# A change to a kernel

A Trainium2 kernel in Tile. Each change is traced through the code before it is run; then its result is given, and at the end why.

## The inputs

From the reference program:

~~~python
D_MODEL = 1024
BATCH = 1
SEQ = 512
DEPTH = 1
N_META = 16
D_FF = 2816
RET_HEADS = 4
RET_DK = 256
RET_DV = 512
RET_CHUNK = 128
ATT_HEADS = 8
ATT_DH = 128
IDX_HEADS = 8
IDX_DH = 64
TOPK_MAX = 256
DSA_QBLOCK = 32
ROPE_THETA = 10000.0
EPS = 1e-6
RET_QK = RET_HEADS * RET_DK
RET_V = RET_HEADS * RET_DV
ATT_W = ATT_HEADS * ATT_DH
IDX_Q = IDX_HEADS * IDX_DH
IN_SPLITS = (RET_QK, RET_QK, RET_V, RET_V, ATT_W, ATT_W, ATT_W, IDX_Q, IDX_DH, IDX_HEADS, D_MODEL, D_MODEL)
D_IN = sum(IN_SPLITS)
kernel_name = 'hybrid_retention_dsa_macaron'
_drawn_inputs = setup_inputs
def setup_inputs(seed: int = 0) -> dict:
    key = jax.random.key(seed)
    ks = jax.random.split(key, 16)
    f32 = jnp.float32
    def dense(k, fan_in, fan_out):
        return jax.random.normal(k, (DEPTH, fan_in, fan_out), f32) * fan_in ** -0.5
    def gain(k, shape):
        return 1.0 + 0.02 * jax.random.normal(k, shape, f32)
    return {
        'x': jax.random.normal(ks[0], (BATCH, SEQ, D_MODEL), f32),
        'meta_tokens': jax.random.normal(ks[1], (N_META, D_MODEL), f32),
        'ffn1_norm': gain(ks[2], (DEPTH, D_MODEL)),
        'ffn1_w_gate': dense(ks[3], D_MODEL, D_FF),
        'ffn1_w_up': dense(ks[4], D_MODEL, D_FF),
        'ffn1_w_down': dense(ks[5], D_FF, D_MODEL),
        'mix_norm': gain(ks[6], (DEPTH, D_MODEL)),
        'w_in': dense(ks[7], D_MODEL, D_IN),
        'w_ret_out': dense(ks[8], RET_V, D_MODEL),
        'w_att_out': dense(ks[9], ATT_W, D_MODEL),
        'w_mix_out': dense(ks[10], D_MODEL, D_MODEL),
        'ffn2_norm': gain(ks[11], (DEPTH, D_MODEL)),
        'ffn2_w_gate': dense(ks[12], D_MODEL, D_FF),
        'ffn2_w_up': dense(ks[13], D_MODEL, D_FF),
        'ffn2_w_down': dense(ks[14], D_FF, D_MODEL),
        'final_norm': gain(ks[15], (D_MODEL,)),
    }
def setup_inputs(seed=0):
    import zlib
    import numpy as np
    out = dict(_drawn_inputs(seed))
    spreads = {}
    factors = {'ffn1_norm': 5.001, 'mix_norm': 3.563, 'ffn2_norm': 7.467, 'final_norm': 2.86}
    for name, (base, spread) in spreads.items():
        noise = np.random.default_rng([zlib.crc32(name.encode()), seed]).standard_normal(out[name].shape)
        drawn = base * np.exp(spread * noise) if base else spread * noise
        out[name] = __import__('jax').numpy.asarray(drawn.astype(out[name].dtype))
    for name, factor in factors.items():
        out[name] = (out[name] * factor).astype(out[name].dtype)
    return out
~~~

## The kernel

This version passes the check below. Parts that the changes do not touch are left out, as marked.

~~~python
import math
from contextlib import ExitStack
import numpy as np
import concourse.bass as bass
import concourse.tile as tile
from concourse import mybir
from concourse.masks import make_identity
from concourse._compat import with_exitstack
F32 = mybir.dt.float32
F32R = mybir.dt.float32r
AF = mybir.ActivationFunctionType
ALU = mybir.AluOpType
PSUM = bass.MemoryType.PSUM
DRAM = bass.MemoryType.DRAM
P = 128
D = 1024
KD = D // P
S = 512
NM = 16
T = S + NM
TX = 576
WPAD = 64
# ... lines 23 to 40 left out
KQ = [0, 112, 240, 256, 496]
UB = 240
# ... lines 43 to 68 left out
def kernel_body(ctx: ExitStack, tc: tile.TileContext, x, meta, g1, wg1, wu1, wd1, gm,
# ... lines 70 to 77 left out
    def pool(name, bufs=1, space=None, side=None):
# ... lines 79 to 81 left out
        return tc.tile_pool(name=name, bufs=bufs, reuse_waits="tile", **kw)
    cpool = ctx.enter_context(tc.tile_pool(name="cpool", bufs=1))
    xpool = ctx.enter_context(tc.tile_pool(name="xpool", bufs=1))
    wpool = ctx.enter_context(tc.tile_pool(name="wpool", bufs=2))
    dpool = ctx.enter_context(tc.tile_pool(name="dpool", bufs=1, space=DRAM))
# ... lines 87 to 95 left out
    def split(src, hi, lo, eng=nc.vector):
        nc.scalar.activation(hi, src, AF.Copy)
        eng.tensor_tensor(lo, src, hi.bitcast(F32), ALU.subtract)
    def split_gain(src, gain, hi, lo):
        ins = nc.scalar.activation(hi, src, AF.Identity, scale=gain)
        nc.vector.scalar_tensor_tensor(lo, src, gain, hi.bitcast(F32), ALU.mult, ALU.subtract)
        return ins
    w_at = [8]
    def load_w(src, nk, n):
        raw = wpool.tile([P, 2048], F32, tag="raw", name="raw", bufs=2)
# ... lines 106 to 108 left out
    def split_w(v, eng=nc.vector):
        nk, n = v.shape[1], v.shape[2]
        hi = wpool.tile([P, 1024 + WPAD], F32R, tag="whi", name="whi", bufs=3)[:, w_at[0] :]
        lo = wpool.tile([P, 1024 + WPAD], F32R, tag="wlo", name="wlo", bufs=3)[:, w_at[0] :]
        hv = hi[:, : nk * n].rearrange("p (k c) -> p k c", k=nk)
        lv = lo[:, : nk * n].rearrange("p (k c) -> p k c", k=nk)
        split(v, hv, lv, eng)
        return hv, lv
    def mm3(outs, w, xs, nk, first=True, last=True, onto=False, between=()):
        wh, wl = w
        for k in range(nk):
# ... lines 120 to 123 left out
            for i, (a, b) in enumerate(((wh, xh), (wh, xl), (wl, xh))):
                for o, sl in outs:
                    nc.tensor.matmul(o, a[:, k, :], b[:, sl], start=first and k == 0 and i == 0,
# ... lines 127 to 143 left out
    def new_x(k, at=0):
# ... lines 145 to 157 left out
    def tmp():
        if tp.get("make"):
            return tp["make"]()
        return tp["pool"].tile([P, T], F32, tag="tmp", name="tmp", bufs=tp["bufs"])
    def folded(ssum, f, t, n=S):
# ... lines 163 to 165 left out
        nc.vector.tensor_tensor(ssum[up, :n], ssum[up, :n], t[up], ALU.add)
# ... lines 167 to 180 left out
    def rstd_of(col, n, dim, dst, sp, psum, tail, apart=False):
        nb = -(-n // P)
        ms = sp.tile([P, 5], F32, tag="ms", name="ms", bufs=2)
        nc.vector.tensor_scalar(ms[:, :nb], col[:, :nb], 1.0 / dim, EPS, ALU.mult, ALU.add)
# ... lines 185 to 216 left out
    def add_square(h, ssum, first, tpool, n=T, bufs=2, eng=nc.gpsimd):
        if first:
            nc.scalar.activation(ssum[:, :n], h, AF.Square)
        else:
            sq = tpool.tile([P, wide(n)], F32, tag="sq", name="sq", bufs=bufs)
            nc.scalar.activation(sq[:, :n], h, AF.Square)
            eng.tensor_tensor(ssum[:, :n], ssum[:, :n], sq[:, :n], ALU.add)
# ... lines 224 to 238 left out
    nc.gpsimd.memset(xlast, 0.0)
    def new_ident2(p):
        tp["ident2"] = p.tile([P, P // 2], F32, tag="ident2", name="ident2")
        nc.gpsimd.tensor_tensor(tp["ident2"], ident[:, : P // 2], ident[:, P // 2 :], ALU.add)
    def in_two(src, hi, lo):
# ... lines 244 to 280 stand in the diff
        def __init__(self, n, width, wg, wu):
            self.n, self.th, self.width, self.wg, self.wu = n, n // 2, width, wg, wu
            self.one, self.two = slice(0, n // 2), slice(n // 2, n)
            self.hid, self.xn, self.ts, self.behind = {}, [], {}, []
        def wsum(self):
            return self.sums.tile([P, 4 * self.n], F32, tag="wsum", name="wsum", bufs=2)
        def room(self, name):
            return self.rooms.tile([P, 4, self.th], F32, tag=name, name=name, bufs=2)
# ... lines 289 to 297 left out
        def hidden(self, f, src, which=(0, 1)):
# ... lines 299 to 305 left out
            return in_two(src, *(hid[f, 2] if len(which) == 2 else hid[f + which[0]]))
        def spare(self, c, name):
            return self.hidp.tile([P, 2, self.width], F32, tag=f"h{c}2", name=name)[:, :, : self.n]
        def gate_of(self, src, t, norm):
            nc.vector.tensor_tensor(t, src, norm, ALU.mult)
            nc.scalar.activation(t, t, AF.Silu)
            nc.vector.tensor_tensor(t, t, norm, ALU.mult)
            return t
# ... lines 314 to 318 left out
        def new_scaled(self):
            self.xn.append(self.wsum().rearrange("p (k t) -> p k t", k=4))
# ... lines 321 to 325 left out
        def add_t(self, n, a, b):
            self.ts[n] = self.room(("g", "st")[n % 2 == 0])
            nc.vector.tensor_tensor(self.ts[n], a, b, ALU.subtract)
        def split_t(self, n):
            split(self.ts[n], *self.tsum(n))
# ... lines 331 to 333 left out
        def moving(self, name):
# ... lines 335 to 337 left out
            k0, sl = {"B11": (0, self.one), "B21": (4, self.one), "B22": (4, self.two)}[name]
            return lambda k: tuple(t[:, sl] for t in xs(k + k0))
# ... lines 340 to 343 left out
        def seven(self, src_w, f, take, soon=False):
            d, th = {}, self.th
            c1, c2 = slice(0, P), slice(P, 2 * P)
            def product(ps, w, j, name, first):
                mm3([(ps[:, :th], slice(0, th))], [t[:, j : j + 4, :] for t in w], self.moving(name), 4, first, True, not first)
            def copy(name, ps):
                d[name] = self.rooms.tile([P, th], F32, tag=name, name=name, bufs=2)
                nc.scalar.activation(d[name], ps[:, :th], AF.Copy)
            def pre1():
                d["raw"] = load_w(src_w[:, f * P : (f + 2) * P], KD, 2 * P)
            def pre2():
                raw = d["raw"]
                s = d["s"] = self.wsum()[:, : 16 * P].rearrange("p (a k c) -> p a k c", a=4, k=4)
                nc.vector.tensor_tensor(s[:, 1], raw[:, :4, c2], raw[:, 4:, c2], ALU.add)
# ... lines 358 to 362 left out
            def run1(w, lower):
                d["X"], d["Z"], d["Y"] = (self.bank(f"psq{c}") for c in "XZY")
                product(d["X"], w, 0, "B11", True)
                copy("p1", d["X"])
                lower()
                product(d["Z"], w, 4, "B21", True)
                take(0, d["Z"], d["p1"])
                self.catch_up()
            def run2(w, lower):
                product(d["X"], w, 0, "T2", False)
                copy("u2", d["X"])
                lower()
                product(d["Y"], w, 4, "T1", True)
                copy("p5", d["Y"])
            def run3(w, lower):
                product(d["X"], w, 0, "T3", False)
                take(3, d["X"], d["p5"])
                lower()
                self.next_sum4()
                product(d["Y"], w, 4, "B22", False)
                take(1, d["Y"], d["u2"])
            def run4(w, lower):
                product(d["X"], w, 0, "T4", False)
                if not soon:
                    lower()
                take(2, d["X"], None)
# ... lines 389 to 394 left out
        def pair_steps(self, f, soon):
            d, th = {}, self.th
            def take_gate(i, ps, other):
                if i == 0:
                    d["g"], d["st"] = self.room("g"), self.room("st")
                g, st = d["g"], d["st"]
                if other is not None:
                    nc.vector.tensor_tensor(g[:, i], ps[:, :th], other, ALU.add)
# ... lines 403 to 408 left out
            def take_up(i, ps, other):
                if i == 0:
                    d["u"] = self.room("g")
                u, st = d["u"], d["st"]
                tiles = u.rearrange("p (a b) t -> p a (b t)", a=2)
                if other is not None:
                    nc.vector.tensor_tensor(u[:, i], ps[:, :th], other, ALU.add)
# ... lines 416 to 437 left out
    if True:
# ... lines 439 to 465 left out
        half = (slice(0, D // 2), slice(D // 2, D))
        xt = [st_pool.tile([n, D], F32, tag=f"xt{b}", name=f"xt{b}") for b, (_, n) in enumerate(bounds)]
# ... lines 468 to 477 left out
        first_raw = [wpool.tile([P, 2048], F32, tag="raw", name="raw", bufs=2)[:, : KD * P]
                     .rearrange("p (k c) -> p k c", k=KD) for _ in range(2)]
        lo, hi = slice(0, 4), slice(4, 8)
        for cs, ks in zip(half, (lo, hi)):
# ... lines 482 to 485 left out
        for b in range(2, 5):
            load_x(b, slice(0, D))
# ... lines 488 to 514 left out
        def new_w():
            return [wpool.tile([P, 1024 + WPAD], F32R, tag=n, name=n, bufs=3)[:, w_at[0] : w_at[0] + 1024]
                    .rearrange("p (k c) -> p k c", k=KD) for n in ("whi", "wlo")]
# ... lines 518 to 533 left out
        junk = st_pool.tile([P, D], F32, tag="junk", name="junk")
        with tc.manual_schedule(engines={mybir.EngineType.PE, mybir.EngineType.Activation, mybir.EngineType.DVE}):
# ... lines 536 to 544 left out
            first = [turned(0, (0, 2)), turned(0, (1, 3))]
            taken(first[0], 0)
            taken(first[1], 0)
            weights(0, lo)
# ... lines 549 to 551 left out
            first += [turned(0, (4, 6)), turned(0, (5, 7))]
            gate_part(0, 0, (0, 1), (2,))
            taken(first[0], 1)
            taken(first[1], 1)
            gate_part(0, 0, (2,))
            gate_part(0, 0, (3,))
            weights(0, hi)
            keep_busy(2)
            taken(first[2], 0)
            taken(first[3], 0)
# ... lines 562 to 564 left out
            kept(first[0], True)
            for k in range(6):
                gate_part(1, 0, (k,), (0, 1))
            taken(first[2], 1)
            taken(first[3], 1)
            kept(first[1], True)
# ... lines 571 to 575 left out
            kept(first[2], False)
            taken(second[0], 0)
            kept(second[0], False)
            kept(first[3], True)
# ... lines 580 to 633 left out
        with tc.manual_schedule(engines=BUSY):
# ... lines 635 to 648 left out
            ts = s1.spare("h", "t")
# ... lines 650 to 667 left out
            ts = s1.spare("h", "t")
# ... lines 669 to 679 left out
        def down(f0, nf, taken_by):
            raws = {}
            steps = []
            for c in range(KD):
# ... lines 684 to 688 left out
                def run(w, lower, c=c):
# ... lines 690 to 707 left out
        steps = down(0, 4, keep_sums)
# ... lines 709 to 717 left out
        first, second = slice(0, 2 * P), slice(2 * P, 4 * P)
# ... lines 719 to 728 left out
        def room(name):
# ... lines 730 to 736 left out
        loads = {0: 2, 2: 2, 4: 1, 5: 2, 7: 2}
# ... lines 738 to 755 left out
        ts = {}
# ... lines 757 to 767 left out
        def early_step(i):
# ... lines 769 to 773 left out
            def run(w, lower):
# ... lines 775 to 858 left out
        class Values:
# ... lines 860 to 909 left out
            def steps(self, nxt, beside):
# ... lines 911 to 913 left out
                def step(i):
# ... lines 915 to 919 left out
                    def run(w, lower):
# ... lines 921 to 925 left out
                            d["Z"] = [sm_tile("psvZ") for _ in range(2)]
# ... lines 927 to 942 left out
                                nc.vector.tensor_tensor(r, d["Z"][t].rearrange("p (c d) -> p c d", c=4), r, ALU.add)
# ... lines 944 to 960 left out
        def gate_step(c0, i):
# ... lines 962 to 964 left out
            def run(w, lower):
# ... lines 966 to 978 left out
        pipe = steps_through(steps)
# ... lines 980 to 1017 left out
    w_at[0] = 0
# ... lines 1019 to 1024 left out
    def rope_swap(ps, cos, sin, half, n, eng=nc.gpsimd):
        a, b = tmp(), tmp()
        av, bv = a[:, :n], b[:, :n]
        for r in range(0, P, 2 * half):
            lo, hi = slice(r, r + half), slice(r + half, r + 2 * half)
# ... lines 1030 to 1080 left out
    def split_values(raw, parts, apart=False):
        src, (hi, lo) = raw[:, 2:4], (p[:, 2:4, :] for p in parts)
        split(raw[:, :2], *(p[:, :2, :] for p in parts))
        nc.scalar.activation(hi, src, AF.Copy)
        late = lambda: nc.vector.tensor_tensor(lo, src, hi.bitcast(F32), ALU.subtract)
# ... lines 1086 to 1097 left out
        at = [32 * i for i in range(1, 3) if order[i] == "h"][0]
        nc.scalar.activation(t[at : at + NM], src, AF.Copy)
        at = 32 * order.index("l")
# ... lines 1101 to 1118 left out
    if True:
# ... lines 1120 to 1130 left out
            heads[0]["raw"] = [rt.tile([P, S], F32, tag="to", name="vraw", bufs=4) for _ in range(4)]
# ... lines 1132 to 1142 left out
        def index_queries(i):
            late = slice(P, S)
# ... lines 1145 to 1206 left out
        def decayed(h):
# ... lines 1208 to 1210 left out
            for kb in range(5):
# ... lines 1212 to 1220 left out
                u0 = UB + NM + KQ[kb] - kb * P
# ... lines 1222 to 1244 left out
            t = rt.tile([P, S], F32, tag="to", name="to", bufs=4)
# ... lines 1246 to 1289 left out
        def tiles(key, src, c0, n, nk=KD, width=P):
# ... lines 1291 to 1301 left out
        def pair():
            next(picks["pairs"], None)
        def proj(name, sl, between, behind):
            def run(w, lower):
# ... lines 1306 to 1317 left out
        def gates_of(h):
# ... lines 1319 to 1348 left out
                    picks["steps"] = select_steps()
# ... lines 1350 to 1365 left out
            if h == 0:
                run0 = runs[0]
                def first(w, lower):
# ... lines 1369 to 1380 left out
        def queries_keys(h):
# ... lines 1382 to 1400 left out
            def k0(ps):
# ... lines 1402 to 1415 left out
            return (steps_of(tiles(("rq", h), w_in, OFF_RQ + h * DK, 2), [proj("psrq", REAL, ((5, pair),) if h == 1 else (), q0), proj("psrq", REAL, (), q1)])
                    + steps_of(tiles(("rk", h), w_in, OFF_RK + h * DK, 2), [proj("psrk", None, (), k0), proj("psrk", None, inside, k1)]))
        def outputs(h, beside):
            def step(i):
                def run(w, lower):
                    if h == 0 and i == 0:
                        ixs.close()
                        ap = mx["acc"] = accs.enter_context(pool("acc", 1, side="right"))
                        acc_r.extend(ap.tile([P, S], F32, tag=f"accr{c}", name=f"accr{c}") for c in range(KD))
# ... lines 1425 to 1435 left out
                    for j in range(2):
# ... lines 1437 to 1445 left out
                        else:
                            TT(a, ps, a, ALU.add)
# ... lines 1448 to 1450 left out
                return run
# ... lines 1452 to 1488 left out
        with tc.manual_schedule(engines=BUSY):
            for _ in range(4):
                next(pipe)
# ... lines 1492 to 1518 left out
        with tc.manual_schedule(engines=BUSY):
            for _ in pipe:
# ... lines 1521 to 1523 left out
        raw = vr["raw"]
# ... lines 1525 to 1542 left out
    with pool("ao") as ao:
        vo = [ao.tile([P, AH, S], F32R, tag=f"vo{i}", name="vo") for i in range(2)]
        ao_parts = [(vo[0][:, c, :], vo[1][:, c, :]) for c in range(AH)]
        with pool("at") as at:
# ... lines 1547 to 1556 left out
            land = [at.tile([P, S - q0], F32, tag=f"land{kb}", name=f"land{kb}") for kb, q0 in enumerate(Q0)]
            land.append(at.tile([NM, NM], F32, tag="land4", name="land4"))
# ... lines 1559 to 1584 left out
            def score(j, q, k):
# ... lines 1586 to 1598 left out
                nc.vector.tensor_tensor_reduce(s[:, :n], sv, bias[j], 1.0, MARK, ALU.add,
# ... lines 1600 to 1612 left out
            def turn(h):
                for j in (2, 1, 0, 3):
                    m = min(-(-(NM + P * (j + 1)) // 32), 16)
                    nc.vector.transpose(cross[:, :m, j, :], prob[j][:, : 32 * m].rearrange("p (b k) -> p b k", k=32))
                nc.vector.transpose(crosst, prob[3][:, S : S + 32])
                d = pd[h % 2]
                for a in range(4):
                    nc.gpsimd.dma_start(d.rearrange("(b i) a c -> a i b c", i=32)[a],
                                        cross[32 * a : 32 * a + 32].rearrange("p b j c -> p b (j c)"))
                nc.gpsimd.dma_start(land[4], crosst[96 : 96 + NM, NM:])
            def turned(h):
                for kb, q0 in enumerate(Q0):
                    nc.sync.dma_start(land[kb].rearrange("p (a c) -> p a c", a=4),
                                      pd[h % 2, kb * P : (kb + 1) * P, :, q0 // 4 :])
            def turned_parts():
                parts = []
                for kb, q0 in enumerate(Q0):
                    ph, pl = part_tiles(kb, S - q0)
                    split(land[kb], ph, pl)
                    parts.append((ph, pl))
                split_rows(land[4], tp["p"][:, :NM], "hlh")
                return parts
            def weigh_turned(h, parts, v):
# ... lines 1636 to 1645 left out
                split(*(t.rearrange(f"p ({o}) -> p a j c", a=4, j=4) for o, t in zip(("a j c", "j a c", "j a c"), (ps, *ao_parts[h]))))
# ... lines 1647 to 1688 left out
            for h in range(AH):
# ... lines 1690 to 1709 left out
                if h == 1:
                    vrs.close()
                    crp = crs.enter_context(pool("cross", 1, side="right"))
                    cross = crp.tile([P, 16, 4, 32], F32, tag="cross", name="cross")
                    for j in range(3):
                        nc.gpsimd.memset(cross[:, 4 * j + 5 :, j, :], 0.0)
                if 0 < h and more:
                    turn(h)
# ... lines 1718 to 1728 left out
        mgp = mgs.enter_context(pool("mgp", 1, side="right"))
        mg = []
        def mo_raw(c):
            def pre():
                if c % 2 == 0:
# ... lines 1734 to 1740 stand in the diff
            tp.update(pool=ou, bufs=3)
            sa = []
            n_left = ga.at
            while ga.at < ga.n:
                sa.append(gate_a(sm_tile("psga")))
            cols = Cols(w_ao, 0, KD)
            for c in range(KD):
# ... lines 1748 to 1756 left out
                nc.vector.tensor_tensor(t, t, acc_r[c], ALU.add)
                if c > 5:
                    next(pipe)
                    next(pipe)
# ... lines 1761 to 1765 left out
    hTok = [hpool.tile([P, D], F32, tag=f"hTok{b}", name=f"hTok{b}") for b in range(4)]
# ... lines 1767 to 1774 left out
    late, f2 = [], {}
    def catch_up():
        now, late[:] = late[:], []
        for do in now:
            do()
    def to_tokens(c, hc):
        half, j = divmod(c, 4)
        for g in range(2):
            t = hTok[2 * half + g]
            nc.vector.transpose(t.rearrange("p (b j i) -> p b j i", j=4, i=32)[:, :, j, :],
                                hc[:, g * 2 * P : (g + 1) * 2 * P].rearrange("p (b i) -> p b i", i=32))
            if j == 3:
                for a in range(4):
                    nc.gpsimd.dma_start(hx[g * 2 * P : (g + 1) * 2 * P, half, a].rearrange("(b q) e -> q b e", q=32),
# ... lines 1789 to 1791 left out
        where, tag = ((omp, "hc0"), (omp, "hc1"), (bp, "caus"), (bp, "score3"))[c % 4]
        hcs[c] = where.tile([P, S], F32, tag=tag, name="hc")
        nc.gpsimd.dma_start(hcs[c], hd[c])
    hts = dpool.tile([2, 2, 4 * P, 4, 64], F32, name="hts")
# ... lines 1796 to 1803 stand in the diff
            self.order = self.FIRST if self.first else self.LATER
        def load(self, n):
            src, r0 = (wg2, wu2)[int(n[0]) - 1], (int(n[1]) - 1) * 4 * P
            t = self.q[n] = places.tile([P, 4, S], F32, tag=f"w{n}", name=f"w{n}")[:, :, : self.n]
# ... lines 1808 to 1810 left out
        def wsum(self, n, j):
            q = self.q
            if n == 1 and j == 0:
                q["s"] = places.tile([P, 4, S], F32, tag="ws", name="ws")[:, :, : self.n]
            o, a, b, op = {1: ("s", "21", "22", ALU.add), 2: ("11", "s", "11", ALU.subtract),
                           3: ("21", *(("22", "11"), ("11", "21"))[self.first], ALU.subtract), 4: ("12", "12", "11", ALU.subtract)}[n]
            TT(*(q[t][:, j : j + 2] for t in (o, a, b)), op)
        def tokens(self, name, k, t):
            ts = slice(t * P, (t + 1) * P)
            if name[0] == "T" and name != "T1":
                return [p[:, int(name[1]) - 2, k, ts] for p in f2["tt"]]
# ... lines 1822 to 1828 stand in the diff
            t = f2["rooms"].tile([P, 1024], F32, tag=f"r{c}", name=name)
            self.room[c] = t.rearrange("p (t c) -> p t c", t=2)[:, :, : self.n]
            return self.room[c]
        def copy(self, c, name, bank):
            nc.scalar.activation(self.new_room(c, name), self.d[bank], AF.Copy)
        def add(self, c, bank):
            TT(self.room[c], self.d[bank], self.room[c], ALU.add)
        def silu(self, c, half):
            t = self.room[c]
            for i in range(2):
                nc.scalar.activation(t[:, i], t[:, i], AF.Silu, scale=rcol[:, 2 * half + i : 2 * half + i + 1])
# ... lines 1840 to 1864 stand in the diff
        def steps(self, posts):
            def step(i):
                n, name, bank_ = self.order[i // 2]
                j, onto = i % 2 * 2, bank_ in [p[2] for p in self.order[: i // 2]]
                def run(w, lower):
                    if i == 0 and self.first:
# ... lines 1871 to 1874 left out
                    for t in range(2):
# ... lines 1876 to 1878 left out
                                nc.tensor.matmul(ps[:, t], a, b[:, k, :], start=not onto and j + k + m == 0,
                                                 stop=j + k == 3 and m == 2, skip_group_check=onto)
                        if t == 0:
                            lower()
# ... lines 1883 to 1889 stand in the diff
    def enter():
        oms.close()
        mgs.close()
        accs.close()
        sel.close()
        mixps.close()
        f2["ps"] = ctx.enter_context(pool("f2ps", 1, PSUM))
        f2["rooms"] = ctx.enter_context(pool("rooms2", 1))
        f2["h4"] = ctx.enter_context(pool("h4", 1))
        f2["later"] = ExitStack()
        tt = f2["later"].enter_context(pool("tt2", 1))
        f2["tt"] = [tt.tile([P, 3, 4, 2 * P], F32R, tag=f"t{c}", name=f"t{c}") for c in "hl"]
    ts1 = RR[:, :1024].rearrange("p (k t) -> p k t", k=4)
    tsum = {}
    def first_t(k):
# ... lines 1905 to 1911 stand in the diff
            TT(tsum[2], xn[1][:, :, two], ts1, ALU.subtract)
        elif n == 3:
            TT(tsum[3], xn[1][:, :, two], xn[0][:, :, two], ALU.subtract)
        else:
            TT(tsum[2], xn[1][:, :, one], tsum[2], ALU.subtract)
    def split_t(n):
        late.append(in_two(tsum[2 if n == 4 else n], *(t[:, n - 2] for t in f2["tt"])))
    def squares(b):
        nc.scalar.activation(RR[:, :1024], hTok[b], AF.Square, accum_out=tok[:, b : b + 1])
    def token_norm():
        nc.vector.tensor_scalar(tok[:, 8:12], tok[:, :4], 1.0 / D, EPS, ALU.mult, ALU.add)
        nc.gpsimd.tensor_tensor(rcol, tok[:, 8:12], mhalf[:, :4], ALU.pow)
    def fetch_tokens():
        for b in range(4):
            nc.gpsimd.dma_start(hTok[b], hx[b * P : (b + 1) * P].rearrange("t h a e -> t (h a e)"))
    beside_mo = {
        0: (lambda: u0.load("21"),), 1: (lambda: u0.load("22"),),
        2: (lambda: u0.load("11"), lambda: u0.wsum(1, 0)),
        3: (lambda: u0.load("12"), lambda: u0.wsum(1, 2)),
# ... lines 1931 to 1937 stand in the diff
        mm3([(ps, slice(0, S))], w, lambda k: mg[k], KD)
        lower()
        catch_up()
        hc, xc = hcs.pop(c), xn[c // 4][:, c % 4, :]
        TT(hc, ps, hc, ALU.add)
        nc.scalar.activation(xc, hc, AF.Identity, scale=gains[:, 2, c : c + 1])
        sl = one if c < 4 else slice(0, S)
        low = in_two(xc[:, sl], *(t[:, sl] for t in new_x(c)))
# ... lines 1946 to 1955 left out
    def in_order(b, c, ps):
        t = hTok[b][:, c * S : (c + 1) * S]
        o = home[b, c] = free.pop()
        for a in range(4):
            view = [x.rearrange("p (j a i) -> p a j i", a=4, i=32)[:, a] for x in (o, ps)]
            STT(view[0], view[1], 0.5, t[:, a * P : (a + 1) * P].rearrange("p (j i) -> p j i", i=32), ALU.mult, ALU.add)
        free.append(t)
    def add_sums(b, c, ps, q=slice(0, S)):
# ... lines 1964 to 1966 left out
        STT(t, ps, 0.5, t, ALU.mult, ALU.add)
    def products(parts, u, b, k, w, j, first, last):
        h, l = u.stationary(k, b)
        for i, (a, m) in enumerate(((h, w[0]), (h, w[1]), (l, w[0]))):
            for ps, cs in parts:
                nc.tensor.matmul(ps, a, m[:, j, cs], start=first and i == 0, stop=last and i == 2)
    wide = slice(0, S)
    down_raw = []
    def new_down(names):
        banks = []
        for t in names:
            t = f2["ps"].tile([P, 1024], F32, tag=t, name="psd")
            banks += [t[:, :S], t[:, S:]]
        return banks
# ... lines 1981 to 1993 stand in the diff
            if k0 == 0 and first:
                banks.extend(new_down(("d0", "d1") if b3 == wide else ("x", "z")))
            for b in range(4):
                o, sl = (banks[b], wide) if b < 3 or b3 == wide else (banks[b][:, b3], b3)
                for k in range(2):
                    products([(o, sl)], u, b, k0 + k, w, k, first and k0 + k == 0, last and k0 + k == u.nf - 1)
# ... lines 2000 to 2002 left out
            if parts:
                f2["kept"] = w
            for do in posts:
                do()
            if last and k0 == u.nf - 2:
# ... lines 2008 to 2014 left out
                else:
                    late.append(take)
        return (pre, lambda: d["raw"], run, 0) + ((parts,) if parts else ())
    fin = {}
    def finish(b, c):
# ... lines 2020 to 2024 left out
        if c == 0:
            nc.vector.tensor_scalar(sums[:, b, 0:1], sums[:, b, 0:1], 1.0 / D, EPS, ALU.mult, ALU.add)
            return None
        ms = p.tile([P, 2], F32, tag="fms", name="fms", bufs=4)
        nc.vector.tensor_scalar(ms[:, 0:1], sums[:, b, 1:2], 1.0 / D, sums[:, b, 0:1], ALU.mult, ALU.add)
# ... lines 2030 to 2040 left out
    def h4_tile(c):
        return f2["h4"].tile([P, 2, S], F32R, tag=f"h{c}", name=f"h{c}")
    def posts_of(u):
        i = u.i
        nxt = units[i + 1] if i + 1 < len(units) else None
        prev = units[i - 1] if i else None
        at = {j: [] for j in range(14)}
        def put(j, *do):
# ... lines 2049 to 2069 stand in the diff
            put(b, lambda: late.append(prev.hidden(0)))
            put(4, lambda: u.wsum(3, 0))
            put(5, lambda: u.copy("B", "u2", "X"), lambda: u.wsum(3, 2))
            put(6, lambda: u.wsum(4, 0))
# ... lines 2074 to 2091 stand in the diff
        for j, s in enumerate(wo[i]):
            steps.append(s)
            if j in places_:
                steps.append(places_[j])
    def four(u, posts):
        banks = ([], [])
# ... lines 2098 to 2111 stand in the diff
        u5.new_hidden(hid_tile)
        late.append(u5.hidden(1))
    steps.append(down(u4, 0, 0, c0, last=False, posts=(second_half,)))
    steps.append(down(u4, 1, 0, c1, last=False, posts=(lambda: u5.hidden(0)(),), parts=kept_parts, b3=slice(0, S // 2)))
    steps.append(down(u5, 0, 0, c0, first=False))
    steps.append(down(u5, 0, 2, c0, first=False, taken_by=finish))
    with tc.manual_schedule(engines=BUSY):
        for _ in range(n_units):
            next(pipe)
    f2["later"].close()
    fp = fin["p"] = ctx.enter_context(pool("f2"))
    fin["gfb"] = fp.tile([P, D], F32, tag="gfb", name="gfb")
    nc.scalar.dma_start(fin["gfb"], gf.partition_broadcast(P))
    fin["sums"] = fp.tile([P, 4, 16], F32, tag="sums", name="sums")
    fin["hg"] = [fp.tile([P, D], F32, tag=f"hg{b}", name=f"hg{b}") for b in range(4)]
    with tc.manual_schedule(engines=BUSY):
        for _ in pipe:
            pass
    raw = load_w(wd2[u5.f0 * P : (u5.f0 + 4) * P, S:], 4, 512)
    ws = [split_w(raw[:, i : i + 2, :]) for i in (0, 2)]
    with tc.manual_schedule(engines=BUSY):
        part = slice(0, S // 2)
        ends = [(c1[b], wide) for b in range(3)] + [(c1[3][:, part], part)]
        for b, end in enumerate(ends):
            for k in range(4):
                products([end], u5, b, k, ws[k // 2], k % 2, False, k == 3)
        part = slice(S // 2, S)
        ends.append((new_down(("d0",))[0][:, : S // 2], part))
        for k in range(2):
            products(ends[4:], u4, 3, k, f2["kept"], k, k == 0, False)
        for k in range(4):
            products(ends[4:], u5, 3, k, ws[k // 2], k % 2, False, k == 3)
# ... lines 2144 to 2151 left out
        for i, (ps, q) in enumerate(ends[3:]):
# ... lines 2153 to 2158 left out
            if i == 0:
                nc.vector.tensor_scalar(sums[:, 3, 0:1], sums[:, 3, 1:2], 1.0 / D, sums[:, 3, 0:1], ALU.mult, ALU.add)
        ms = fp.tile([P, 2], F32, tag="fms", name="fms", bufs=4)
        nc.vector.tensor_scalar(ms[:, 0:1], sums[:, 3, 2:3], 1.0 / D, sums[:, 3, 0:1], ALU.mult, ALU.add)
# ... lines 2163 to 2169 left out
def kernel(**inputs):
# ... lines 2171 to 2176 left out
    for name, a in given.items():
        arrays[f"in_{name}_dram"] = a
        args.append(nc.dram_tensor(f"in_{name}_dram", a.shape, mybir.dt.from_np(a.dtype), kind="ExternalInput").ap())
    for i, (shape, dtype) in enumerate(_OUTS):
        dt = mybir.dt.from_np(np.dtype(dtype))
        args.append(nc.dram_tensor(f"out_{i}_dram", shape, dt, kind="ExternalOutput").ap())
# ... lines 2183 to 2186 left out
~~~

## The check

Each version is built for the chip and then run in the instruction-level simulator with its race detector on. The run must end, and the outputs must be finite and agree with the reference within bounds. A version can fail by a data race, a semaphore race, a deadlock, NaN or inf, wrong values, a read of memory that it has not written, or a refusal by the build. The simulator fills memory that was never written with NaN and refuses most reads of bytes that still belong to an earlier tile. Tile gives a tile its slot at its first write; tiles of one tag take their slots in the order in which the code first writes them, while other ready work may be reordered; a deadlock over slots is found when the kernel is built.

## Change 1, to the kernel above

~~~diff
--- before.py
+++ after.py
@@ -244,37 +244,39 @@
         nc.scalar.activation(hi, src, AF.Copy)
         return lambda: nc.vector.tensor_tensor(lo, src, hi.bitcast(F32), ALU.subtract)
     BUSY = {mybir.EngineType.PE, mybir.EngineType.Activation, mybir.EngineType.DVE}
-    def steps_through(steps):
-        ws = {}
+    def steps_through(steps, lead=lambda i: 2):
+        ws, at = {}, {"upper": 2, "lower": 2}
         def pre(i):
             if i < len(steps):
                 steps[i][0]()
         def upper(i):
-            if i < len(steps):
-                v = steps[i][1]()
-                n, c = v.shape[1:]
-                at = (*steps[i], w_at[0])[3]
-                if len(steps[i]) > 4:
-                    hi, lo = steps[i][4]()
-                else:
-                    hi, lo = (wpool.tile([P, 1024 + WPAD], F32R, tag=t, name=t, bufs=3)[:, at : at + n * c]
-                              .rearrange("p (k c) -> p k c", k=n) for t in ("whi", "wlo"))
-                ws[i] = (hi, lo, in_two(v, hi, lo))
-        def lower(i):
-            if i < len(steps):
-                ws[i][2]()
+            v = steps[i][1]()
+            n, c = v.shape[1:]
+            at_ = (*steps[i], w_at[0])[3]
+            if len(steps[i]) > 4:
+                hi, lo = steps[i][4](n, c)
+            else:
+                hi, lo = (wpool.tile([P, 1024 + WPAD], F32R, tag=t, name=t, bufs=3)[:, at_ : at_ + n * c]
+                          .rearrange("p (k c) -> p k c", k=n) for t in ("whi", "wlo"))
+            ws[i] = (hi, lo, in_two(v, hi, lo))
+        def lowers():
+            while at["lower"] < at["upper"]:
+                ws[at["lower"]][2]()
+                at["lower"] += 1
         for i in range(4):
             pre(i)
         for i in range(2):
             upper(i)
             yield
-            lower(i)
+            ws[i][2]()
             yield
         i = 0
         while i < len(steps):
             pre(i + 4)
-            upper(i + 2)
-            steps[i][2](ws.pop(i)[:2], lambda: lower(i + 2))
+            while at["upper"] <= min(i + lead(i), len(steps) - 1):
+                upper(at["upper"])
+                at["upper"] += 1
+            steps[i][2](ws.pop(i)[:2], lowers)
             yield
             i += 1
     class Sevens:
@@ -1734,7 +1736,8 @@
                     raws["mo", c] = load_w(w_mo[:, c * P : (c + 2) * P], KD, 2 * P)
             return pre, lambda: raws["mo", c // 2 * 2][:, :, c % 2 * P : (c % 2 + 1) * P]
         steps = []
-        pipe = steps_through(steps)
+        lead_from, lead_to = KD, []
+        pipe = steps_through(steps, lambda i: 3 if i >= lead_from and (not lead_to or i < lead_to[0]) else 2)
         steps += [(*mo_raw(c), lambda w, lower, c=c: mo_run[0](c, w, lower)) for c in range(KD)]
         mo_run = []
         with pool("ou") as ou:
@@ -1796,8 +1799,8 @@
     class Rows:
         LATER = [("11", "B11", "X"), ("12", "B21", "Z"), ("11", "T2", "X"), ("s", "T1", "Y"),
                  ("21", "T3", "X"), ("12", "B22", "Y"), ("22", "T4", "X")]
-        FIRST = [("11", "B11", "X"), ("12", "B21", "Z"), ("12", "B22", "V"), ("11", "T2", "X"),
-                 ("s", "T1", "Y"), ("21", "T3", "X"), ("22", "T4", "X")]
+        FIRST = [("11", "B11", "X"), ("12", "B21", "Z"), ("s", "T1", "Y"), ("11", "T2", "X"),
+                 ("12", "B22", "Y"), ("21", "T3", "X"), ("22", "T4", "X")]
         def __init__(self, i, f0, nf):
             self.i, self.f0, self.nf, self.n = i, f0, nf, nf * P
             self.first, self.q, self.d, self.room = i == 0, {}, {}, {}
@@ -1822,7 +1825,7 @@
             late_half = name in ("T1", "B22")
             return [p[:, late_half * 2 * P :][:, ts] for p in xs(k + 4 * (name[1] == "2" and name[0] == "B"))]
         def bank(self, name):
-            tag = {"X": ("x", "d0")[self.first], "V": "d1"}.get(name, "z")
+            tag = {"X": ("x", "d0")[self.first], "Y": ("z", "d1")[self.first]}.get(name, "z")
             t = f2["ps"].tile([P, 1024], F32, tag=tag, name=f"psq{name}")
             self.d[name] = t.rearrange("p (t c) -> p t c", t=2)[:, :, : self.n]
         def new_room(self, c, name):
@@ -1840,25 +1843,26 @@
         def gated(self, c, up, gate, half):
             for i in range(2):
                 STT(self.room[c][:, i], up[:, i], rcol[:, 2 * half + i : 2 * half + i + 1], gate[:, i], ALU.mult, ALU.mult)
-        def turn(self, c, to, land, half):
+        def turn(self, c, to, half):
             src = self.room[c]
-            n = 2 * self.n
-            cross = f2["rooms"].tile([P, 1024], F32, tag=f"r{to}", name="cross")[:, :n].rearrange("p (b c t) -> p b c t", t=2, c=32)
+            cross = f2["rooms"].tile([P, 1024], F32, tag=f"r{to}", name="cross")[:, : 2 * self.n].rearrange("p (b c t) -> p b c t", t=2, c=32)
             for t in range(2):
                 nc.vector.transpose(cross[:, :, :, t], src[:, t].rearrange("p (b k) -> p b k", k=32))
             d = hts[self.i % 2, half, : self.n]
             for a in range(4):
                 nc.gpsimd.dma_start(d.rearrange("(b i) a e -> a i b e", i=32)[a],
                                     cross[32 * a : 32 * a + 32].rearrange("p b c t -> p b (c t)"))
-            t = f2["rooms"].tile([P, 1024], F32, tag=f"r{land}", name="land")[:, :n].rearrange("p (k e) -> p k e", k=self.nf)
+        def fetch(self, land, half):
+            d = hts[self.i % 2, half, : self.n]
+            t = f2["rooms"].tile([P, 1024], F32, tag=f"r{land}", name="land")[:, : 2 * self.n].rearrange("p (k e) -> p k e", k=self.nf)
             self.d["land", half] = t
-            nc.gpsimd.dma_start(t, d.rearrange("(k p) a e -> p k (a e)", p=P))
+            nc.sync.dma_start(t, d.rearrange("(k p) a e -> p k (a e)", p=P))
         def new_hidden(self, make):
             self.hid = [make(c) for c in "hl"]
         def hidden(self, half):
             sl = slice(half * 2 * P, (half + 1) * 2 * P)
             views = [t.rearrange(o, t=2) for t, o in zip((self.d.pop(("land", half)), *(h[:, : self.nf, sl] for h in self.hid)),
-                                                         ("p k (q t) -> p k q t", "p k (t q) -> p k q t", "p k (t q) -> p k q t"))]
+                                                         ("p k (q t) -> p k t q", "p k (t q) -> p k t q", "p k (t q) -> p k t q"))]
             return in_two(*views)
         def stationary(self, k, b):
             return [h[:, k, b * P : (b + 1) * P] for h in self.hid]
@@ -1883,7 +1887,7 @@
                             catch_up()
                     for do in posts.get(i, ()):
                         do()
-                return (lambda: None, lambda: self.q[n][:, j : j + 2], run)
+                return (lambda: None, lambda: self.q[n][:, j : j + 2], run, 0)
             return [step(i) for i in range(14)]
     units = [Rows(i, f0, nf) for i, (f0, nf) in enumerate(((0, 4), (4, 4), (8, 4), (12, 4), (16, 2), (18, 4)))]
     u0 = units[0]
@@ -1905,7 +1909,7 @@
         low = in_two(ts1[:, k], *(t[:, two] for t in xs(k)))
         late.append(low)
     def new_t(n):
-        t = f2["rooms"].tile([P, 1024], F32, tag="rD" if n == 2 else "rC", name=f"ts{n}") if n < 4 else None
+        t = f2["rooms"].tile([P, 1024], F32, tag="rD" if n == 2 else "rB", name=f"ts{n}") if n < 4 else None
         if n < 4:
             tsum[n] = t.rearrange("p (k t) -> p k t", k=4)
         if n == 2:
@@ -1931,7 +1935,7 @@
         4: (lambda: TT(ts1, xn[0][:, :, two], xn[0][:, :, one], ALU.subtract), lambda: first_t(0), lambda: first_t(1)),
         5: (lambda: first_t(2), lambda: first_t(3), lambda: u0.wsum(3, 0)),
         6: (lambda: u0.wsum(3, 2),),
-        7: (lambda: u0.wsum(2, 0), lambda: u0.wsum(2, 2), fetch_tokens),
+        7: (fetch_tokens,),
     }
     def mo_tile(c, w, lower):
         ps = sm_tile("psmo")
@@ -1981,13 +1985,11 @@
     def down(u, c, k0, banks, first=True, last=True, posts=(), taken_by=None, parts=None, b3=wide):
         d = {}
         def pre():
-            if len(down_raw) % 2 == 0:
-                d["t"] = wpool.tile([P, 2048], F32, tag="raw", name="raw", bufs=2).rearrange("p (k c) -> p k c", k=4)
-                down_raw.append(d["t"])
-                d["raw"] = d["t"][:, :2]
-            else:
-                d["raw"] = down_raw[-1][:, 2:]
-                down_raw.append(None)
+            if not down_raw:
+                t = wpool.tile([P, 2048], F32, tag="raw", name="raw", bufs=2).rearrange("p (h k c) -> p h k c", h=2, k=2)
+                down_raw.extend(t[:, i] for i in range(2))
+            down_raw.append(down_raw.pop(0))
+            d["raw"] = down_raw[-1]
             rows = slice((u.f0 + k0) * P, (u.f0 + k0 + 2) * P)
             nc.sync.dma_start(d["raw"], wd2[rows, c * S : (c + 1) * S].rearrange("(k p) c -> p k c", p=P))
         def run(w, lower):
@@ -2049,21 +2051,21 @@
             at[j] += do
         gate_of = lambda c, half: lambda: u.silu(c, half)
         if u.first:
-            put(0, lambda: u.wsum(4, 0))
-            put(1, lambda: u.copy("A", "p1", "X"), lambda: u.wsum(4, 2))
+            put(0, lambda: u.wsum(2, 0))
+            put(1, lambda: u.copy("A", "p1", "X"), lambda: u.wsum(2, 2))
             put(2, lambda: new_t(2))
             put(3, lambda: split_t(2), lambda: u.add("A", "Z"))
-            put(4, lambda: new_t(3))
-            put(5, lambda: split_t(3), lambda: squares(0), lambda: squares(1))
-            put(6, lambda: new_t(4), lambda: squares(2), lambda: squares(3), token_norm)
-            put(7, lambda: u.copy("B", "u2", "X"), lambda: split_t(4), gate_of("A", 0))
-            put(9, lambda: u.copy("C", "p5", "Y"), lambda: u.add("B", "Y"), lambda: u.add("B", "V"), gate_of("B", 1))
+            put(4, lambda: u.wsum(4, 0))
+            put(5, lambda: u.copy("C", "p5", "Y"), lambda: u.wsum(4, 2), lambda: new_t(3), lambda: squares(0))
+            put(6, lambda: split_t(3), lambda: squares(1), lambda: new_t(4), lambda: squares(2))
+            put(7, lambda: u.copy("B", "u2", "X"), lambda: split_t(4), lambda: squares(3), token_norm)
+            put(8, gate_of("A", 0))
+            put(9, lambda: u.add("B", "Y"), gate_of("B", 1))
             put(11, lambda: u.add("C", "X"))
-            loads = {6: "11", 8: "12", 9: "21", 11: "22"}
+            loads = {5: "11", 7: "12", 8: "21", 10: "22"}
         else:
             make = h4_tile if prev.nf == 2 else hid_tile
-            a, b = (1, 3) if u.nf == 4 else (2, 4)
-            put(0, lambda: u.wsum(2, 0))
+            a, b = (2, 4) if u.nf == 4 else (4, 6)
             put(a, lambda: prev.new_hidden(make), lambda: late.append(prev.hidden(1)))
             put(1, lambda: u.copy("A", "p1", "X"), lambda: u.wsum(2, 2))
             put(3, lambda: u.add("A", "Z"), gate_of("A", 0))
@@ -2074,18 +2076,20 @@
             put(7, lambda: u.copy("C", "p5", "Y"), lambda: u.wsum(4, 2))
             put(9, lambda: u.add("C", "X"))
             put(11, lambda: u.add("B", "Y"), gate_of("B", 1))
-            loads = {4: "11", 7: "21", 9: "12", 11: "22"}
-        put(12, lambda: u.gated("C", u.room["C"], u.room["B"], 1), lambda: u.turn("C", "D", "C", 1))
-        put(13, lambda: u.gated("A", u.d["X"], u.room["A"], 0), lambda: late.append(lambda: u.turn("A", "B", "D", 0)))
+            loads = {3: "11", 7: "21", 9: "12", 11: "22"}
+        put(12, lambda: u.gated("C", u.room["C"], u.room["B"], 1), lambda: u.turn("C", "D", 1), lambda: u.fetch("C", 1))
+        put(13, lambda: u.gated("A", u.d["X"], u.room["A"], 0), lambda: late.append(turn_rest))
+        def turn_rest():
+            u.turn("A", "B", 0)
+            u.fetch("D", 0)
         if nxt:
             for j, n in loads.items():
                 put(j, lambda n=n: nxt.load(n))
         if u.first:
-            late_sums = [lambda: nxt.wsum(1, 0), lambda: nxt.wsum(1, 2)]
-            put(13, lambda: late.extend(late_sums))
+            put(13, lambda: late.extend(sums_of(nxt)))
         return at
     def sums_of(u):
-        return (lambda: u.wsum(1, 0), lambda: u.wsum(1, 2))
+        return (lambda: u.wsum(1, 0), lambda: u.wsum(1, 2), lambda: u.wsum(2, 0))
     wo = [u.steps(posts_of(u)) for u in units]
     steps += wo[0]
     def woven(i, places_):
@@ -2098,14 +2102,22 @@
         return [down(u, c, k0, banks[c], posts=p) for (c, k0), p in zip(((0, 0), (0, 2), (1, 0), (1, 2)), posts)]
     for i in (1, 2, 3):
         d = four(units[i - 1], ((), (), (), sums_of(units[i + 1])))
-        woven(i, dict(zip((4, 7, 10, 13), d)))
+        woven(i, dict(zip((7, 9, 11, 13), d)))
     d = four(units[3], ((), sums_of(units[5]), (), ()))
-    woven(4, {6: d[0], 13: d[1]})
+    woven(4, {8: d[0], 13: d[1]})
     woven(5, {6: d[2], 13: d[3]})
     n_units = len(steps)
+    pair = []
+    def other_parts(n, c):
+        if not pair:
+            pair.extend(wpool.tile([P, 2048], F32R, tag="raw", name="wpair", bufs=2).rearrange("p (h c) -> p h c", h=2)[:, i] for i in range(2))
+        return [t[:, : n * c].rearrange("p (k c) -> p k c", k=n) for t in pair]
+    for i in range(lead_from + 3, n_units, 4):
+        steps[i] = (*steps[i], other_parts)
+    lead_to.append(n_units - 3)
     u4, u5 = units[4:]
     c0, c1 = [], []
-    def kept_parts():
+    def kept_parts(n, c):
         t = places.tile([P, 4, S], F32R, tag="w11", name="kept")
         return t[:, 0:2], t[:, 2:4]
     def second_half():
~~~

### Trace

1. The hunks in order.
 - `steps_through`: takes `lead`, keeps counters `at["upper"]` and `at["lower"]`; `lowers()` flushes all pending low halves; the fifth tuple element is called as `(n, c)`.
 - Last pipe: lead 3 for `lead_from` (8) <= i < `lead_to[0]`, else 2.
 - `FIRST`: T1 third, B22 fifth on Y; `bank` puts Y of unit 0 on tag d1.
 - `turn` split into `turn` and `fetch`; `fetch` issues from `nc.sync`; `hidden` views permuted.
 - `Rows.steps` tuples gain a 0.
 - `new_t(3)` goes to tag rB instead of rC.
 - `beside_mo[7]` loses both `wsum(2, ...)`.
 - `down.pre`: one raw tile, two halves, recycled through `down_raw`.
 - `posts_of`: posts and loads moved; `sums_of` also does `wsum(2, 0)`.
 - Weave places change; `other_parts` serves every fourth step from a raw-tag tile; `lead_to` = `n_units - 3`; `kept_parts(n, c)`.

2. `steps_through`, first trips. At i=0 with lead 2, `at["upper"]` is 2, so upper(2) runs, and `lowers()` does lower(2). This equals the old order. At i=8 the bound becomes 11, so uppers 10 and 11 run and both lowers follow inside run 8. Could `ws.pop(i)` remove an entry whose lower is pending? Lowers of step i flush in a run at least one step before i, so no.

3. whi and wlo have `bufs=3`, while lead 3 keeps four weights live. Steps 11, 15, 19, ... use the pair. At i=8 live are 8, 9, 10 in slots and 11 in the pair. At i=9, upper(12) takes the slot of 8, whose matmuls are already issued. At i=12, upper(15) rewrites the pair after run 11. Live weights never exceed three slots plus the pair, which answers the deadlock question there.

4. Is the tuple length right for `steps[i][4]`? `Rows.steps` now returns four elements, `down` returns four without parts, and `other_parts` becomes index 4. `kept_parts` takes `(n, c)`. The pair is F32R [P, 2048], 8 KiB, the same slot size as raw; views `[:, : n * c]` with n=2, c at most 512 give 1024 of each 1024-wide half. It fits exactly.

5. Unit 0 weight sums. `wsum(3)` in `beside_mo` 5 and 6 reads raw 11. Step 0 split 11[0:2] at global i=6 and step 1 split 11[2:4] at i=7; `wsum(2, 0)` and `(2, 2)` in posts 0 and 1 come afterwards. T2 is now local step 6, split at local 3. `wsum(4)` in posts 4 and 5 rewrites 12; B21 (steps 2, 3) was split by local 0, and B22 (steps 8, 9) is split at local 5 and 6. Loads 5 "11", 7 "12", 8 "21", 10 "22" each follow the last split: 22 is last split at local 10, and its post comes after `lower()`. The order holds.

6. Later units: `sums_of` adds `wsum(2, 0)`, rewriting 11[0:2]. For unit 2 it runs in the down after local 13; step 0 of unit 2 was split two positions earlier, with its lower. T2 is step 4, split at step 1. Fine. Load 3 "11" precedes `wsum(3)` and `wsum(4)` of the same unit in code, but it writes a new tile of tag w11. If that pool has one slot, the write waits for the old tile's last reader at post 7; if more, it has its own slot. Nothing before local 11 needs the new tile, so no cycle is seen.

7. PSUM. X on d0, Z on z, Y on d1. T1 fills Y in steps 4, 5, post 5 copies it to C, B22 accumulates on it in steps 8, 9 through `onto`, and post 9 adds Y to B, giving u2 + p5 + B22. The old code added Y and V separately: the same sum. `new_down(("d0", "d1"))` comes in unit 1, after the last reads at posts 9 and 13.

8. rB: `new_t(3)` at post 5, `split_t(3)` at post 6, with its low half in `late`. Post 7's `copy("B", ...)` makes a new rB tile; it must wait for that low half. The catch-up in step 7 is guarded by partly left-out lines, but it precedes posts in the printed body. `squares` writes RR from post 5, after `new_t(2)` read ts1 at post 2. token_norm at 7 precedes the silu at 8.

9. `fetch` on sync reads hts written by gpsimd DMAs. The Trainium skill says queue placement does not order such DMAs and that the issuing engine must wait on the completion semaphore; Tile draws that wait from the RAW on the DRAM tile. `hidden` views all become p, k, t, q with the same element mapping. In units 1 to 3 the previous hidden is made at posts 2 and 4, and the first down stands after local 7, past the late low half; in unit 4 it is made at posts 4 and 6, and the first down stands after local 8. Closed.

10. `down_raw`, by hand. First call: list [t0, t1], pop t0, append, raw = t0. Second: t1. Third: t0 again. So a down's pre overwrites the raw half of the down two before. Is that half already split? Within an iteration `pre(i + 4)` stands before the upper loop. With lead 3, the down at p is split at p-3, and a down at p+2 is fetched at p-2: safe. With lead 2, the down at p is split at p-2, in the same iteration but after the fetch.

11. Where are downs consecutive with lead 2? n_units = 8 + 84 + 16 = 108. The last woven step, 107, is a down, and 108 to 111 are the four appended downs. Halves by count: 107 is #15 (half 1), 108 half 0, 109 half 1, 110 half 0, 111 half 1. `lead_to[0]` is 105.
 - i=104, lead 3: pre(108) writes half 0; upper(107), lower(107).
 - i=105, lead 2: pre(109) writes half 1, after 107 was split; no upper, since the bound is 107.
 - i=106: pre(110) writes half 0 with rows of u5; then the bound is 108, and upper(108) reads half 0.
 - i=107: pre(111) writes half 1; then upper(109) reads half 1.
 So 108 splits the weights of 110, and 109 those of 111.

12. Could dependency tracking rescue this? These are two writes then a read of one tile; tracking orders the read after the latest write. No race, no uninitialised bytes. Step 108 multiplies u4's hidden by wd2 rows of u5 for columns 0:512. Step 109 takes `u5.f0 + 2` rows of columns 0:512 in place of u4's rows of columns 512:1024, and `f2["kept"]` carries that on. Two of 22 d_ff blocks are wrong in every output column, on all tokens: finite and large.

13. Forecast: the build and the synchronisation should hold, since lead, pair, PSUM and room changes all closed. The recycled halves of `down_raw` in the lead-2 tail are certain on every schedule, so finite wrong values are expected.

Verdict before the run: it gives wrong values (chance of passing: 5 in 100).

### Result

The version deadlocked.

~~~text
DeadlockException: Deadlock detected!
Tile raw_12162 (needed by I-12163, InstDMACopy from kernel.py::1994) is waiting for a slot of tag 'raw' (without tag= or offset=, a tile's tag is its name) of pool 'wpool' (bufs=2); all of that tag's slots are held by wpair_11771, wpair_11772.
Tile w11_12159 (needed by I-12160, InstDMACopy from kernel.py::1813) is waiting for a slot of tag 'w11' (without tag= or offset=, a tile's tag is its name) of pool 'places2' (bufs=1); all of that tag's slots are held by w11_11905.
Tile w12_12303 (needed by I-12304, InstDMACopy from kernel.py::1813) is waiting for a slot of tag 'w12' (without tag= or offset=, a tile's tag is its name) of pool 'places2' (bufs=1); all of that tag's slots are held by w12_11951.
Tile w21_12238 (needed by I-12239, InstDMACopy from kernel.py::1813) is waiting for a slot of tag 'w21' (without tag= or offset=, a tile's tag is its name) of pool 'places2' (bufs=1); all of that tag's slots are held by w21_11971.
Tile w22_12386 (needed by I-12387, InstDMACopy from kernel.py::1813) is waiting for a slot of tag 'w22' (without tag= or offset=, a tile's tag is its name) of pool 'places2' (bufs=1); all of that tag's slots are held by w22_12009.
If the tiles on a line above must be live at the same time, raise bufs= for their tag or give some of them another tag.
  line 2195, in kernel: with tile.TileContext(nc) as tc:
~~~

## Trying a fix

The message names two tiles, wpair_11771 and wpair_11772, as holders of both slots of `raw`, and raw_12162, a down's tile, as the one waiting. In `other_parts` the call `wpool.tile(...)` stands inside the generator given to `pair.extend`, so it runs for i = 0 and i = 1: two tiles, one half used of each. Both are rewritten every fourth step up to 107, so neither slot frees before the first down's `pre` needs one. The waits for w11, w12, w21 and w22 are likely what follows. The repair tried here makes one tile and takes two views. The value fault of steps 10 to 12 also stands: the repair tried here lets lead 3 still hold at i=105 and i=106, so that steps 108 and 109 are split before `pre(110)` and `pre(111)` rewrite their halves.

~~~diff
--- before.py
+++ after.py
@@ -2111,9 +2111,10 @@
     def other_parts(n, c):
         if not pair:
-            pair.extend(wpool.tile([P, 2048], F32R, tag="raw", name="wpair", bufs=2).rearrange("p (h c) -> p h c", h=2)[:, i] for i in range(2))
+            t = wpool.tile([P, 2048], F32R, tag="raw", name="wpair", bufs=2).rearrange("p (h c) -> p h c", h=2)
+            pair.extend(t[:, i] for i in range(2))
         return [t[:, : n * c].rearrange("p (k c) -> p k c", k=n) for t in pair]
     for i in range(lead_from + 3, n_units, 4):
         steps[i] = (*steps[i], other_parts)
-    lead_to.append(n_units - 3)
+    lead_to.append(n_units - 1)
     u4, u5 = units[4:]
     c0, c1 = [], []
~~~

One wpair tile leaves the other `raw` slot to the downs, and the final `load_w` can take the pair's slot after step 107. Step 108 is split at i=105 in the slot of 104, and step 109 at i=106 in the kept w11 tile, whose predecessor was last read at unit 5's post 7; three slots plus the pair suffice. The risk is an ordering in left-out lines or a room that the deadlock hid, but the printed order closes. Chance of passing: 80 in 100.

The patched version passed the check.

The pass confirms that one `wpair` tile removes the deadlock and that the values agree with the reference; the patched version was not run on a chip. The patch cures both faults and gives up only the early cut, since lead 3 now ends at i=107 instead of i=105. No run tested the `lead_to` line alone, so the value fault rests on the recount. The four `places2` waits were called likely consequences and are gone.

## Why change 1 failed

A tag in SBUF has `bufs` slots, and the tile of each executed `tile()` call takes one of them at its first write and keeps it until that tile's last use. The message and the code give this rule. In the printed code before the change, each `raw` tile of the pipe served a few steps and was then released, so two slots served them in turn.

The second fault has its own rule: the refill of a recycled half must come, in program order, after the split that reads its old contents. Before the change each pair of downs made a new tile, so the slot wait protected those bytes.

On a chip. The build stops while the instructions are being ordered, so no program exists and nothing reaches a chip.

The trace in hindsight. Step 4 went wrong. It sized the pair as "F32R [P, 2048], 8 KiB, the same slot size as raw" and concluded "It fits exactly". It assumed one tile with two halves and never counted how often `wpool.tile` is called under `for i in range(2)`. Nor did it set the pair's lifetime against `bufs=2` and the new `raw` tile in `down`. All of this was printed. Step 3's "three slots plus the pair" closed a deadlock question for `whi` and `wlo` only. Step 13's "lead, pair ... all closed" inherited the error, so its forecast that the build should hold was false. Step 1 had already described the pair as "a raw-tag tile", one tile where the code makes two.

The fault of steps 10 to 12 recounts correctly: `pre(110)` and `pre(111)` overwrite halves not yet split. The failing version never reached it, because the build stopped first. The patched version does not have it, since steps 108 and 109 are split one trip earlier.

To carry over. When a change keeps a tile across many steps in a tag that others also use, count the `tile()` calls actually executed, comprehensions included, and set the slots held to the last use against `bufs` and the next tile of that tag.
